# A change to a kernel

A Trainium2 kernel in raw Bass. Each change is traced through the code before it is run; then its result is given, and at the end why.

## The inputs

From the reference program:

~~~python
D_MODEL = 1024
BATCH = 1
SEQ = 256
DEPTH = 2
N_MIXERS = 2
N_GLA_LAYERS = (DEPTH + 1) // 2
N_ATTN_LAYERS = DEPTH // 2
GRID_W = 64
GLA_HEADS = 4
GLA_KEY_DIM = D_MODEL // 2
GLA_VAL_DIM = D_MODEL
GLA_DK = GLA_KEY_DIM // GLA_HEADS
GLA_DV = GLA_VAL_DIM // GLA_HEADS
GLA_GATE_RANK = 16
GLA_GATE_NORMALIZER = 16.0
GLA_CHUNK = 64
GLA_IN_DIM = 2 * GLA_KEY_DIM + 2 * GLA_VAL_DIM + 2 * GLA_GATE_RANK
ATTN_HEAD_DIM = 128
ATTN_Q_HEADS = D_MODEL // ATTN_HEAD_DIM
ATTN_KV_HEADS = 2
ATTN_GROUP = ATTN_Q_HEADS // ATTN_KV_HEADS
ATTN_QKV_DIM = (ATTN_Q_HEADS + 2 * ATTN_KV_HEADS) * ATTN_HEAD_DIM
QUERY_BLOCK = 128
ROPE_THETA = 10000.0
ROPE_PAIRS_PER_AXIS = ATTN_HEAD_DIM // 4
D_FF = 2816
CONV_WIDTH = 3
NORM_EPS = 1e-6
N_A = (DEPTH + 1) // 2
N_B = DEPTH // 2
WIDTH = 3 * D_MODEL // 2
LRU_HEADS = 12
LRU_BLOCK = WIDTH // LRU_HEADS
CONV_A = 4
CONV_B = 3
LRU_C = 8.0
_drawn_inputs = setup_inputs
def setup_inputs(seed=0):
    out = dict(first_inputs(seed))
    for name, value in second_inputs(seed + 1).items():
        if name != "x":
            out[name + "_2"] = value
    return out
def setup_inputs(seed=0):
    import zlib
    import numpy as np
    out = dict(_drawn_inputs(seed))
    spreads = {}
    factors = {'norm_mix': 3.498,
     'norm_ffn': 4.679,
     'gla_norm': 7.648,
     'attn_q_norm': 8.0,
     'attn_k_norm': 8.0,
     'ffn_b_conv': 4.774,
     'norm_g_2': 3.184,
     'a_conv_b_2': 9.587,
     'a_gate_b_2': 33.029,
     'final_g_2': 8.026}
    for name, (base, spread) in spreads.items():
        noise = np.random.default_rng([zlib.crc32(name.encode()), seed]).standard_normal(out[name].shape)
        drawn = base * np.exp(spread * noise) if base else spread * noise
        out[name] = __import__('jax').numpy.asarray(drawn.astype(out[name].dtype))
    for name, factor in factors.items():
        out[name] = (out[name] * factor).astype(out[name].dtype)
    return out
~~~

## The kernel

This version passes the check below. Parts that the changes do not touch are left out, as marked.

~~~python
import math
from contextlib import ExitStack
import numpy as np
import concourse.bass as bass
from concourse import mybir
P = 128
D = 1024
S = 256
T = S // P
KC = D // P
EPS = 1e-6
GLA_HEADS, GLA_DK, GLA_DV, GLA_RANK, CHUNK = 4, 128, 256, 16, 64
GLA_KEYS = GLA_HEADS * GLA_DK
GATE_NORM = 16.0
Q_HEADS, KV_HEADS, HD = 8, 2, 128
GROUP = Q_HEADS // KV_HEADS
D_FF = 2816
WIDTH = 1536
LRU_HEADS = WIDTH // P
LRU_C = 8.0
UNIT = 2048
RAW = 3
RING = 6
FFN_ITERS = D_FF // 256
LRU_ITERS = LRU_HEADS // 2
SC_ITERS = WIDTH // P
U_Q, U_K, U_V, U_G, U_GO = 0, 2, 4, 8, 12
U_FFN = [16, 59]
FFN_UNITS = 3 * FFN_ITERS
U_KV = U_FFN[0] + FFN_UNITS
U_AQ, U_AO = U_KV + 2, U_KV + 6
assert U_AO + 4 == U_FFN[1]
U_LRU = U_FFN[1] + FFN_UNITS
U_SC = U_LRU + 3 * LRU_ITERS
# ... lines 35 to 41 stand in the diff
C_GB = C_FFN[1] + 8 * D_FF // P
C_LCONV = C_GB + 2 * GLA_HEADS
C_LGB = C_LCONV + 5 * LRU_HEADS
C_LAM = C_LGB + 2 * LRU_HEADS
C_SCONV = C_LAM + LRU_HEADS
N_PAR = C_SCONV + 3 * SC_ITERS
R_FINAL, R_QN, R_KN = 0, D, D + HD
N_ROW = R_KN + HD
# ... lines 50 to 60 left out
def lru_plan():
# ... lines 62 to 67 left out
    assert u == U_SC
    return units
def up_unit(base, e, k):
    return base + k if e == 0 else base + 3 * e - 1 + k
# ... lines 72 to 77 stand in the diff
TURNED_BANKS = [(GEN["kv"] + 2) % 4, (GEN["kv"] + 3) % 4]
PAIRS = Q_HEADS // 2
STEPS = T * PAIRS
LRU_AHEAD = [([5], [6], [7]), ([8], [9], []), ([10], [11], [12]), ([13], [14], [15]), ([16], [17], [18]),
             ([], [], []), ([], [], [19])]
LRU_AHEAD = [[[U_LRU + u for u in units] for units in step] for step in LRU_AHEAD]
FREED = {"ffn0": 1, "mix1": 2, "ao": 3, "ffn1": 4, "lru": 5, "sc": 6, "final": 7}
LAYERS = ["ffn0", "mix1", "ffn1", "lru", "sc", "final"]
NTH = {n: i for i, n in enumerate(NORMS)}
HALVES = 2 * T
FRONT = {n: i + 2 * (i > 0) for i, n in enumerate(NORMS)}
HI = {n: (1 + KC) * i - (KC if i else 0) for i, n in enumerate(NORMS)}
# ... lines 90 to 98 left out
SUM_SC = 2 * (2 * FFN_ITERS - 1)
RMS = {"mix0": 0, "gla": 2, "k": 4, "q": 5}
ROOTS = ["ffn0", "mix1", "ffn1", "lru", "sc", "final"]
SUMS = {"mix0": 0, "gla": 4, "ffn0": 6, "mix1": 10, "ffn1": 14, "lru": 18, "sc": 22, "final": 26}
class Chain:
    def __init__(self, eng, sem):
        self.eng, self.sem, self.n, self.per, self.i = eng, sem, 0, 0, 0
# ... lines 106 to 112 left out
    def leave(self, trips):
        assert self.n - self.start == self.per, (self.n - self.start, self.per)
        self.n, self.per, self.i = self.start + self.per * trips, 0, 0
def two_block_kernel(nc, x_in, stream, par_in, row_in, wr_in, gup_in, gatew_in, rope_in, out):
# ... lines 117 to 119 left out
    with ctx:
        def sem(name):
            return ctx.enter_context(nc.semaphore(name))
        top = (nc.sbuf_base + 63) // 64 * 64
        def put(name, shape, dt=f32, at=None):
            nonlocal top
            offset = top if at is None else at
            if at is None:
                top += (4 * int(np.prod(shape[1:])) + 63) // 64 * 64
            return nc.alloc_sbuf_tensor_at(name, shape, dt, offset=offset)
        raw = put("raw", [P, RAW, UNIT])
        w_hi = put("w_hi", [P, RING, UNIT], f32r)
        w_lo = put("w_lo", [P, RING, UNIT], f32r)
        x = put("x", [P, T, D])
        hh = put("hh", [P, KC, 2, S], f32r)
        h_hi, h_lo = hh[:, :, 0, :], hh[:, :, 1, :]
        par = put("par", [P, N_PAR])
        row = put("row", [P, N_ROW])
        wr = put("wr", [P, KC, 2 * GLA_RANK])
        gup = put("gup", [RANKS, 2, GLA_KEYS], f32r)
        rope = put("rope", [P, T, 2, HD])
        ident = put("ident", [P, P])
        causal = put("causal", [P, T, P])
        chunk_on = put("chunk_on", [P, S])
        power = put("power", [P, 20])
# ... lines 145 to 150 stand in the diff
        xn = put("xn", [P, T, D])
        a_hi = put("a_hi", [P, 2, 2, S], f32r)
        a_lo = put("a_lo", [P, 2, 2, S], f32r)
        stage_at = top
        gatew_at = nc.sbuf_usable_end // 64 * 64 - 4 * LRU_HEADS * 2 * P
        gatew = put("gatew", [P, LRU_HEADS, 2 * P], at=gatew_at)
        def stage(at, end, *buffers):
            made = []
            for name, shape in buffers:
                made.append(put(name, shape, at=at))
                at += (4 * int(np.prod(shape[1:])) + 31) // 32 * 32
            assert at <= end, (buffers[0][0], at - end)
# ... lines 163 to 180 left out
        tabs, rtmp = stage(xn_at + 8 * D, stage_at, ("tabs", [P, 2, 2, T, HD]), ("rtmp", [P, D]))
        sq = put("sq", [P, D], at=xn_at)
        pt = put("pt", [P, 2, 2, S], at=xn_at)
        kn = put("kn", [P, T, KV_HEADS * HD], at=xn_at + 4 * D + 2 * D)
        pm = put("pm", [P, 2, 2, S], at=xn_at + 4 * D)
        xc, gg, rg, ig, ug, iu = stage(stage_at, gatew_at, *((n, [P, 2, S]) for n in ("xc", "gg", "rg", "ig", "ug", "iu")))
        xb, sgate, su, aa = stage(xn_at, xn_at + 4 * T * D, *((n, [P, 2, S]) for n in ("xb", "sgate", "su", "aa")))
        yy, actl = ig, iu
        pp, ct, sgs, ys, acts = stage(stage_at, gatew_at, *((n, [P, S]) for n in ("pp", "ct", "sgs", "ys", "acts")))
        ring = ctx.enter_context(nc.psum_tensor("ring", [P, 4, 512], f32))
        acc = ctx.enter_context(nc.psum_tensor("acc", [P, T, D], f32))
        x_loaded = [sem(f"x_loaded{t}") for t in range(T)]
# ... lines 193 to 199 stand in the diff
        hi_split = sem("hi_split")
        lo_split = sem("lo_split")
        used = sem("used")
        filled = sem("filled")
        ring_free = sem("ring_free")
        acc_free = [sem(f"acc_free{t}") for t in range(T)]
        sumsq = sem("sumsq")
# ... lines 207 to 212 stand in the diff
        h_front = sem("h_front")
        h_hi_ready = sem("h_hi_ready")
        h_lo_ready = sem("h_lo_ready")
        heads_hi_ready = sem("heads_hi_ready")
# ... lines 217 to 225 left out
        a_hi_ready, a_lo_ready = sem("a_hi_ready"), sem("a_lo_ready")
# ... lines 227 to 239 left out
        cross_ready, summed = sem("cross_ready"), sem("summed")
        ffn_conv = sem("ffn_conv")
        pp_ready = sem("pp_ready")
        branch_free = sem("branch_free")
        conv_ready = sem("conv_ready")
# ... lines 245 to 251 stand in the diff
                return ring[:, kc // 4, kc % 4 * P:(kc % 4 + n) * P]
            return acc[:, 1 if name == "turn" else t, kc * P:(kc + n) * P]
        def o_of(t, h):
            return ring[:, 2 * t + h // 2, h % 2 * GLA_DV:(h % 2 + 1) * GLA_DV]
        def copies(a):
            return a[:, :, :].rearrange("p k (c n) -> p k c n", c=COPIES)
        def z_of(d, h):
            return acc[:, d, h * S:(h + 1) * S]
        def squared(t):
            return sq if t == 0 else qr[:, 0, :]
        def heads_of(n):
            if n < PAIRS:
                where = acc[:, 0, n % 2 * 512:n % 2 * 512 + S]
# ... lines 265 to 269 left out
        def _(sp):
            def load(u, i=0, half=False):
                n = UNIT // 2 if half else UNIT
                src = stream[bass.ds(MOVED.get(u, u) + 3 * i, 1), :, 0:n].rearrange("o p n -> (o p) n")
                sp.dma_start(raw[:, u % RAW, 0:n], src).then_inc(raw_loaded[u % RAW], 16)
            for t in range(T):
                sp.dma_start(x[:, t, :], x_in[0, t * P:(t + 1) * P, :]).then_inc(x_loaded[t], 16)
            sp.dma_start(par[:, :], par_in).then_inc(consts_loaded, 16)
            sp.dma_start(wr[:, :, :], wr_in.rearrange("p (c n) -> p c n", c=KC)).then_inc(consts_loaded, 16)
# ... lines 279 to 283 left out
            def loads(first, end):
                whole = (end - first) // RAW
                with sp.Fori(0, whole) as i:
                    for k in range(RAW):
                        sp.wait_ge(lo_split, RAW * i + first + k - RAW + 1)
                        load(first + k, i)
                for u in range(first + RAW * whole, end):
                    sp.wait_ge(lo_split, u - RAW + 1)
                    load(u)
            first = RAW
            for base in U_FFN:
                end = base + FFN_UNITS - 5
                loads(first, end)
                for u in range(end, end + RAW):
                    sp.wait_ge(lo_split, u - RAW + 1)
# ... lines 299 to 314 stand in the diff
            own.mark(nc.gpsimd.memset(ident[:, :], 1.0))
            own.wait()
            nc.gpsimd.affine_select(out=ident[:, :], in_=ident[:, :], compare_op=ALU.is_equal, fill=0.0,
                                    base=0, pattern=[[-1, P]], channel_multiplier=1).then_inc(made, 1)
# ... lines 319 to 334 left out
            def rms_of_x(name):
                for t in range(T):
                    pool.wait_ge(sumsq, SUMS[name] + 2 * t + 1)
                    part = nc.gpsimd.tensor_scalar(half_mean[:, t:t + 1], stat[:, 2 * t:2 * t + 1], EPS, None, ALU.add)
                    if name in ROOTS:
                        part.then_inc(half_ready, 1)
# ... lines 341 to 343 left out
                    pool.wait_ge(sumsq, SUMS[name] + 2 * t + 2)
                    own.mark(nc.gpsimd.tensor_tensor(mean[:, t:t + 1], stat[:, 2 * t + 1:2 * t + 2], half_mean[:, t:t + 1], ALU.add))
                    own.wait()
                    nc.gpsimd.tensor_tensor(rstd[:, t:t + 1], mean[:, t:t + 1], power[:, t:t + 1], ALU.pow).then_inc(rms_ready, 1)
            rms_of_x("mix0")
            pool.dma_start(row[:, :], row_in.partition_broadcast(P)).then_inc(rows_loaded, 16)
            pool.dma_start(rope[:, :, :, :], rope_in.rearrange("p (t a n) -> p t a n", t=T, a=2)).then_inc(rows_loaded, 16)
            for t in range(T):
                pool.wait_ge(sumsq, SUMS["gla"] + t + 1)
# ... lines 353 to 369 left out
                pool.wait_ge(head_sumsq, t + 2)
                rms(Q_HEADS * t, Q_HEADS, HD, by=HD)
            rms_of_x("ffn1")
            pool.dma_start(gatew[:, :, :], gatew_in.rearrange("p (h n) -> p h n", h=LRU_HEADS)).then_inc(gatew_loaded, 16)
# ... lines 374 to 379 stand in the diff
            def split(u, i=0, half=False):
                n = UNIT // 2 if half else UNIT
                act.wait_ge(raw_loaded[u % RAW], 16 * (u // RAW + 1) + 16 * (RING // RAW) * i)
                if u >= RING:
                    act.wait_ge(used, u - RING + 1 + RING * i)
                nc.scalar.activation(w_hi[:, u % RING, 0:n], raw[:, u % RAW, 0:n], ACT.Copy).then_inc(hi_split, 1)
            def crossed(units, k):
                act.wait_ge(used, units)
                nc.scalar.activation(usum[:, k, :, :], ring[:, 2 * k:2 * k + 2, S:2 * S], ACT.Copy).then_inc(cross_ready, 1)
            def sums(t, name, halves=(0, 1)):
                for half in halves:
                    if name != "mix0":
# ... lines 392 to 397 stand in the diff
                n = T * ROOTS.index(name) + t
                act.wait_ge(half_ready, n + 1)
                act.wait_ge(sumsq, SUMS[name] + 2 * t + 2)
                nc.scalar.activation(root[:, n:n + 1], stat[:, 2 * t + 1:2 * t + 2], ACT.Sqrt, bias=half_mean[:, t:t + 1]).then_inc(root_ready, 1)
            def root_table(name):
                n = T * len(ROOTS) + ROOTS.index(name)
                nc.scalar.activation(root[:, n:n + 1], ident[:, 0:1], ACT.Sqrt)
            def high(name, t, kc):
                c = C_GAMMA[name] + kc
                return nc.scalar.activation(h_hi[:, kc, t * P:(t + 1) * P], turned_at(name, t, kc), ACT.Copy, scale=par[:, c:c + 1])
# ... lines 408 to 426 left out
            def late_boundary(name):
# ... lines 428 to 431 left out
                nc.scalar.activation(xn[:, 0, 512:D], x[:, 0, 512:D], ACT.Copy, scale=rstd[:, 0:1]).then_inc(xn_front, 1)
# ... lines 433 to 440 left out
            nc.scalar.activation(copies(wr_hi), wr[:, :, :].unsqueeze(2).to_broadcast([P, KC, COPIES, 2 * GLA_RANK]),
                                 ACT.Copy).then_inc(wr_hi_ready, 1)
# ... lines 443 to 447 left out
            nc.scalar.activation(lam_e[:, :], lam_p[:, :], ACT.Exp, scale=-1.0).then_inc(lam_ready, 1)
            split(2)
            act.wait_ge(gup_loaded, 16 * COPIES)
            nc.scalar.activation(gup[:, :, :], gup_raw[:, :, :], ACT.Copy).then_inc(gup_hi_ready, 1)
# ... lines 452 to 466 left out
            for d in range(2):
                nc.scalar.activation(lt[:, d, :, :], lt[:, d, :, :], ACT.Ln, bias=1.0).then_inc(soft_ready, 1)
            for u in range(5, 9):
                split(u)
            def exps(h):
# ... lines 472 to 474 left out
                nc.scalar.activation(ep[:, :, :], la[:, :, h, :], ACT.Exp, scale=1.0 / GATE_NORM).then_inc(exps_ready, 1)
                nc.scalar.activation(en[:, :, :], la[:, :, h, :], ACT.Exp, scale=-1.0 / GATE_NORM).then_inc(exps_ready, 1)
                nc.scalar.activation(ed[:, :, :], dd[:, :, :], ACT.Exp, scale=1.0 / GATE_NORM).then_inc(exps_ready, 1)
            exps(0)
            split(9)
            act.wait_ge(used, U_V + 4)
            for t in range(T):
                nc.scalar.activation(v[:, t, :], acc[:, t, :], ACT.Copy).then_inc(v_ready, 1)
# ... lines 483 to 487 left out
            act.wait_ge(used, U_G + 4)
            for t in range(T):
                nc.scalar.activation(sg[:, t, :], acc[:, t, :], ACT.Silu).then_inc(sg_ready, 1)
            for t in range(T):
                if t == 1:
                    split(16)
                for h in range(GLA_HEADS):
# ... lines 495 to 498 left out
                    own.mark(last) if h < GLA_HEADS - 1 else last.then_inc(sumsq, 1)
# ... lines 500 to 557 left out
            def squares(t, half):
# ... lines 559 to 567 left out
                at = slice(half * 512, (half + 1) * 512)
                nc.scalar.activation(squared(t)[:, at], acc[:, t, at], ACT.Square).then_inc(sq_ready, 1)
            def exps2(n):
# ... lines 571 to 575 left out
                for k in range(2):
                    h = 2 * j + k
                    nc.scalar.activation(pm[:, n % 2, k, :], ring[:, SCORE_BANKS[n % 2], k * S:(k + 1) * S], ACT.Exp,
                                         bias=nb[:, n % 2, k:k + 1], scale=rstd[:, Q_HEADS * t + h:Q_HEADS * t + h + 1],
                                         accum_out=sm[:, n % 2, k:k + 1]).then_inc(exp_ready, 1)
# ... lines 581 to 639 left out
            def branch_taken(j):
                act.wait_ge(used, LRU_UNIT["x", j] + 1)
                if j == 0:
                    nc.scalar.activation(xb[:, :, :], ring[:, 0:2, S:2 * S], ACT.Copy).then_inc(branch_crossed, 1)
                else:
                    act.wait_ge(conv_ready, j)
                    nc.scalar.activation(xb[:, :, :], ring[:, BRANCH_BANK, :].rearrange("p (k s) -> p k s", k=2),
                                         ACT.Copy).then_inc(branch_free, 1)
# ... lines 648 to 666 left out
            def tanhs(e):
# ... lines 668 to 670 left out
                for k in range(2):
                    h = 2 * e + k
                    nc.scalar.activation(ug[:, k, :], rg[:, k, :], ACT.Tanh, scale=sp4[:, h:h + 1]).then_inc(tanh_ready, 1)
            def lru_taps(j):
# ... lines 675 to 677 left out
                for k in range(2):
                    c = C_LCONV + 5 * (2 * j + k)
                    last = nc.scalar.activation(xc[:, k, :], xb[:, k, :], ACT.Identity,
                                                scale=par[:, c + 3:c + 4], bias=par[:, c + 4:c + 5])
                last.then_inc(taps_ready, 1)
            def decays(e):
                for k in range(2):
                    h = 2 * e + k
                    nc.scalar.activation(aa[:, k, :], rg[:, k, :], ACT.Exp, scale=sp8[:, h:h + 1]).then_inc(decay_ready, 1)
            def roots(e, parts=(slice(0, 2),)):
                act.wait_ge(tanh_ready, 2 * e + 2)
                for k in parts:
                    nc.scalar.activation(su[:, k, :], ug[:, k, :], ACT.Sqrt).then_inc(sqrt_ready, 1)
            def gated(j):
                act.wait_ge(used, LRU_UNIT["g", j] + 1)
                if j == 0:
                    nc.scalar.activation(gg[:, :, :], ring[:, 2:4, S:2 * S], ACT.Copy).then_inc(gate_crossed, 1)
# ... lines 695 to 700 left out
            def act_high(e):
                act.wait_ge(act_ready, STEP_LRU + e + 1)
                act.wait_ge(used, LRU_UNIT["d", e - 2] + 1 if e >= 2 else U_LRU)
                nc.scalar.activation(a_hi[:, e % 2, :, :], actl[:, :, :], ACT.Copy).then_inc(a_hi_ready, 1)
# ... lines 705 to 735 left out
            for k in range(2):
                act.wait_ge(act_ready, STEP_LRU + e + k + 1)
                if k == 0:
                    act.wait_ge(used, LRU_UNIT["d", e - 2] + 1)
                nc.scalar.activation(a_hi[:, e % 2, k, :], actl[:, k, :], ACT.Copy).then_inc(a_hi_ready, 1)
            late_boundary("sc")
            for u in range(U_SC + 2, U_SC + 4):
                split(u)
# ... lines 744 to 750 stand in the diff
                nc.scalar.activation(ct[:, :], pp[:, :], ACT.Identity, scale=par[:, bass.ds(c + 2, 1)], bias=0.0).then_inc(taps_ready, 1)
# ... lines 752 to 780 stand in the diff
            def split(u, i=0, half=False):
                n = UNIT // 2 if half else UNIT
                dve.wait_ge(hi_split, u + 1 + RING * i)
                nc.vector.tensor_tensor(w_lo[:, u % RING, 0:n], raw[:, u % RAW, 0:n], w_hi[:, u % RING, 0:n].bitcast(f32),
                                        ALU.subtract).then_inc(lo_split, 1)
            def split_half(u, half):
                at = slice(half * UNIT // 2, (half + 1) * UNIT // 2)
                dve.wait_ge(hi_split, u + 1)
                last = nc.vector.tensor_tensor(w_lo[:, u % RING, at], raw[:, u % RAW, at], w_hi[:, u % RING, at].bitcast(f32), ALU.subtract)
                own.mark(last) if half == 0 else last.then_inc(lo_split, 1)
            def inverted(name, t):
                n = T * ROOTS.index(name) + t
                dve.wait_ge(root_ready, n + 1)
                last = nc.vector.reciprocal(rstd[:, t:t + 1], root[:, n:n + 1])
# ... lines 795 to 800 stand in the diff
            def normed(name, t, half):
                if name in ROOTS:
                    if half == 0:
                        inverted(name, t)
                else:
                    dve.wait_ge(rms_ready, RMS[name] + t + 1)
                at = slice(half * 512, (half + 1) * 512)
                nc.vector.tensor_scalar(xn[:, t, at], x[:, t, at], rstd[:, t:t + 1], None, ALU.mult).then_inc(xn_ready, 1)
# ... lines 809 to 839 left out
            def residual(layer, units, t, halves=(0, 1)):
                for half in halves:
                    if (t, half) != (T - 1, 1):
                        dve.wait_ge(bank_done, (2 * T - 1) * (layer - 1) + 2 * t + half + 1)
                    else:
                        dve.wait_ge(used, units)
                    at = slice(half * 512, (half + 1) * 512)
                    nc.vector.tensor_tensor(x[:, t, at], acc[:, t, at], x[:, t, at], ALU.add).then_inc(
                        (half_added, acc_free[t])[half], 1)
# ... lines 849 to 876 left out
            def summing(units, k):
                dve.wait_ge(cross_ready, units)
                nc.vector.tensor_tensor(usum[:, k, :, :], ring[:, 2 * k:2 * k + 2, 0:S], usum[:, k, :, :],
                                        ALU.add).then_inc(summed, 1)
# ... lines 881 to 967 left out
            def differences(h):
                for d in range(2):
                    by_chunk = la[:, d, h, :].rearrange("p (c n) -> p c n", n=CHUNK)
                    end = by_chunk[:, :, CHUNK - 1:CHUNK] if d == 0 else by_chunk[:, :, 0:1]
# ... lines 972 to 1014 left out
            for t in range(T):
                dve.wait_ge(rms_ready, RMS["gla"] + t + 1)
                for h in range(GLA_HEADS):
                    at = slice(h * GLA_DV, (h + 1) * GLA_DV)
# ... lines 1019 to 1044 left out
            def ffn(n):
                B, C, J, M = U_FFN[n], C_FFN[n], STEP_FFN[n], SUM_FFN[n]
                def conv(e, i, k, alone=False):
                    dve.wait_ge(taps_ready, 2 * J + 2 * e + k + 1 + 4 * i)
                    for tap, out_at, in_at in ((0, slice(1, S), slice(0, S - 1)), (2, slice(0, S - 1), slice(1, S))):
                        for half in range(2):
                            c = C + 8 * (2 * e + k) + 4 * half + tap + 32 * i
                            lo = half * S
                            at = ring[:, 2, lo + in_at.start:lo + in_at.stop] if alone else usum[:, k, half, in_at]
# ... lines 1054 to 1134 left out
            for t in range(T):
                scale = rstd[:, 16 + t * KV_HEADS:16 + (t + 1) * KV_HEADS].unsqueeze(2).to_broadcast([P, KV_HEADS, HD])
# ... lines 1137 to 1279 left out
            def lru_gate(j):
                if j == 0:
                    dve.wait_ge(gate_crossed, 1)
                    nc.vector.tensor_tensor(gg[:, :, :], ring[:, 2:4, 0:S], gg[:, :, :], ALU.add).then_inc(gate_summed, 1)
# ... lines 1284 to 1290 left out
            def act_low(e):
                dve.wait_ge(a_hi_ready, STEP_LRU + e + 1)
                nc.vector.tensor_tensor(a_lo[:, e % 2, :, :], actl[:, :, :], a_hi[:, e % 2, :, :].bitcast(f32),
                                        ALU.subtract).then_inc(a_lo_ready, 1)
            for j in range(LRU_ITERS):
# ... lines 1296 to 1305 left out
                if j == LRU_ITERS - 1:
                    dve.wait_ge(act_ready, STEP_LRU + j)
                    dve.wait_ge(used, LRU_UNIT["d", e - 2] + 1)
                    nc.vector.tensor_copy(a_hi[:, e % 2, :, :], actl[:, :, :]).then_inc(a_hi_ready, 1)
# ... lines 1310 to 1329 left out
            for k in range(2):
                dve.wait_ge(a_hi_ready, STEP_LRU + e + k + 1)
# ... lines 1332 to 1338 left out
            def sc_step(e, i=0, splits=3):
                c = C_SCONV + 3 * e + 6 * i
                summing(SUM_SC + 2 * e + 1 + 4 * i, 0)
                dve.wait_ge(summed, SUM_SC + 2 * e + 1 + 4 * i)
                nc.vector.tensor_tensor(pp[:, :], usum[:, 0, 0, :], usum[:, 0, 1, :], ALU.mult).then_inc(pp_ready, 1)
                if splits:
                    split(U_SC + 4 + 3 * e, i, half=sc_half(U_SC + 4 + 3 * e))
                dve.wait_ge(taps_ready, 2 * STEP_LRU + LRU_ITERS + e + 1 + 2 * i)
                own.mark(nc.vector.scalar_tensor_tensor(out=ct[:, 1:S], in0=pp[:, 0:S - 1], scalar=par[:, bass.ds(c + 1, 1)],
                                                        in1=ct[:, 1:S], op0=ALU.mult, op1=ALU.add))
                own.wait()
                own.mark(nc.vector.scalar_tensor_tensor(out=ct[:, 2:S], in0=pp[:, 0:S - 2], scalar=par[:, bass.ds(c, 1)],
                                                        in1=ct[:, 2:S], op0=ALU.mult, op1=ALU.add))
                if splits:
                    summing(SUM_SC + 2 * e + 2 + 4 * i, 1)
                    dve.wait_ge(summed, SUM_SC + 2 * e + 2 + 4 * i)
                    branch = usum[:, 1, 0, :]
                else:
                    dve.wait_ge(gate_ready, STEP_SC + e)
                    branch = ring[:, 2, 0:S]
                own.wait()
                own.mark(nc.vector.tensor_tensor(ys[:, :], branch, ct[:, :], ALU.mult))
                dve.wait_ge(gate_ready, STEP_SC + e + 2 * i)
                own.wait()
                nc.vector.tensor_tensor(acts[:, :], ys[:, :], sgs[:, :], ALU.mult).then_inc(act_ready, 1)
# ... lines 1364 to 1389 stand in the diff
            h_parts, w_parts, a_parts = (h_hi, h_lo), (w_hi, w_lo), (a_hi, a_lo)
            def ready(u, i=0):
                pe.wait_ge(lo_split, u + 1 + RING * i)
            def bank(g, i=0):
# ... lines 1394 to 1425 left out
            def merged(u, k, i=0, done=None):
                ready(u, i)
                if done is not None:
                    pe.wait_ge(summed, done)
                for f in range(2):
                    for kc in range(KC):
                        lo = kc * 256 + f * P
                        nc.tensor.matmul(ring[:, 2 * k + f, :], w_hi[:, u % RING, lo:lo + P], hh[:, kc, :, :],
                                         start=kc == 0, stop=False, skip_group_check=True)
                    for kc in range(KC):
                        lo = kc * 256 + f * P
                        last = nc.tensor.matmul(ring[:, 2 * k + f, 0:S], w_lo[:, u % RING, lo:lo + P], h_hi[:, kc, :],
                                                start=False, stop=kc == KC - 1, skip_group_check=True)
                last.then_inc(used, 1)
            def first_pair(name, u, turn_at=(1, KC - 2)):
# ... lines 1441 to 1456 left out
                for k in range(2):
# ... lines 1458 to 1467 left out
                    last.then_inc(used, 1)
            def wide(u, b, i=0, g=None, free=None):
                ready(u, i)
                if free is not None:
                    pe.wait_ge(*free)
                if g is not None:
                    bank(g, i)
                slot = u % RING
                for f in range(2):
                    for kc in range(KC):
                        for n, (a, c) in enumerate(PARTS):
                            lo = kc * 256 + f * P
                            last = nc.tensor.matmul(ring[:, b, f * S:(f + 1) * S], w_parts[a][:, slot, lo:lo + P],
                                                    h_parts[c][:, kc, :], start=kc == 0 and n == 0,
                                                    stop=kc == KC - 1 and n == 2, skip_group_check=True)
                last.then_inc(used, 1)
            def tall(u, lhs, kcs, first, end, i=0, layer_ends=False, tiles=range(T), halves=(0, 1)):
                ready(u, i)
                slot = u % RING
                for t in tiles:
                    for half in halves:
                        for j, kc in enumerate(kcs):
                            for n, (a, c) in enumerate(PARTS):
                                last = nc.tensor.matmul(acc[:, t, half * 512:(half + 1) * 512], lhs(a, kc, t),
                                                        w_parts[c][:, slot, j * D + half * 512:j * D + (half + 1) * 512],
                                                        start=first and j == 0 and n == 0,
                                                        stop=end and j == len(kcs) - 1 and n == 2, skip_group_check=True)
                        if layer_ends and (t, half) != (T - 1, 1):
                            last.then_inc(bank_done, 1)
                if T - 1 in tiles and 1 in halves:
                    last.then_inc(used, 1)
# ... lines 1499 to 1600 left out
            for t in range(T):
                for h in range(GLA_HEADS):
                    if (t, h) == (0, 0):
                        pe.wait_ge(ring_free, GEN["att"] + 2 * GLA_HEADS)
                    at = slice(h * GLA_DV, (h + 1) * GLA_DV)
                    far = (1 - t) * P
                    nc.tensor.matmul(o_of(t, h), qT[:, h, t * P:(t + 1) * P], v[:, t, at], start=True, stop=False,
                                     skip_group_check=True)
# ... lines 1609 to 1624 left out
            def ffn(n, after):
# ... lines 1626 to 1632 left out
                def down(e, u, i=0, end=False, tiles=range(T), halves=(0, 1)):
                    pe.wait_ge(a_lo_ready, J + e + 1 + 2 * i)
                    tall(u, lambda a, kc, t: a_parts[a][:, e % 2, kc, t * P:(t + 1) * P], (0, 1), (e, i) == (0, 0), end, i,
                         layer_ends=end, tiles=tiles, halves=halves)
# ... lines 1637 to 1657 left out
            for t in range(T):
                g = GEN["kv"] + t
                bank(g)
                for rank, parts in enumerate((((0, 0), (0, 1)), ((1, 0),))):
                    if (t, rank) == (0, 1):
                        turn("mix1", 1)
                    for kc in range(KC):
                        (has_high, has_low_of)[rank]("mix1", t, kc)
                        at = slice(kc % 4 * 512, (kc % 4 + 1) * 512)
                        for a, c in parts:
                            last = nc.tensor.matmul(ring[:, g % 4, :], of_h(a, kc, t), w_parts[c][:, (U_KV + kc // 4) % RING, at],
                                                    start=(rank, kc, c) == (0, 0, 0), stop=rank == 1 and kc == KC - 1,
                                                    skip_group_check=True)
# ... lines 1671 to 1736 left out
            def pv(n):
                t, j = n // PAIRS, n % PAIRS
                pe.wait_ge(pt_ready, n + 1)
                if t == 0:
                    if n >= 2:
                        pe.wait_ge(o_free, n - 1)
                    else:
                        pe.wait_ge(acc_free[0], FREED["ao"])
# ... lines 1745 to 1752 left out
            def project_heads(t, n, halves=(0, 1)):
                if t:
                    pe.wait_ge(o_free, PAIRS + n + 1)
                if (t, n) == (1, 0):
                    pe.wait_ge(acc_free[1], FREED["ao"])
# ... lines 1758 to 1827 left out
            for j in range(LRU_ITERS + 2):
                if 1 <= j < LRU_ITERS:
                    wide(LRU_UNIT["x", j], BRANCH_BANK, free=(branch_free, j))
                    gates(j - 1)
                    wide(LRU_UNIT["g", j], GATE_BANK, free=(gate_free, j))
                if j == LRU_ITERS - 1:
                    gates(j)
                if j >= 2:
                    e = j - 2
                    if e < LRU_ITERS - 1:
                        pe.wait_ge(a_lo_ready, STEP_LRU + e + 1)
                        tall(LRU_UNIT["d", e], lambda a, kc, t: a_parts[a][:, e % 2, kc, t * P:(t + 1) * P], (0, 1), first=e == 0, end=False)
                    else:
                        last_tall(LRU_UNIT["d", e], e % 2, STEP_LRU + e)
# ... lines 1842 to 1853 stand in the diff
            sc_down(0, U_SC + 4)
            with pe.Fori(0, (SC_ITERS - 4) // 2) as i:
# ... lines 1856 to 1865 stand in the diff
    made = w.reshape(-1, rows // P, P, w.shape[1]).transpose(0, 2, 1, 3).reshape(-1, P, rows // P * w.shape[1])
    return list(np.pad(made, ((0, 0), (0, 0), (0, UNIT - made.shape[2]))))
def tiles(a, n=P):
    return np.asarray(a).reshape(-1, n).T
def weight_stream(w):
# ... lines 1871 to 1876 left out
    for first in (2 * GLA_KEYS, 2 * GLA_KEYS + D):
# ... lines 1878 to 1900 left out
    sc_in, sc_down = w["b_w_in_2"][0], tall_units(w["b_w_out_2"][0], P)
# ... lines 1902 to 1929 left out
    both = np.stack([np.concatenate([cos, cos], axis=1), np.concatenate([-sin, sin], axis=1)], axis=1)
# ... lines 1931 to 1959 left out
~~~

## The check

Each version is built for the chip and then run in the instruction-level simulator with its race detector on. The run must end, and the outputs must be finite and agree with the reference within bounds. A version can fail by a data race, a semaphore race, a deadlock, NaN or inf, wrong values, a read of memory that it has not written, or a refusal by the build. The simulator fills memory that was never written with NaN and refuses most reads of bytes that still belong to an earlier tile.

## Change 1, to the kernel above

~~~diff
--- before.py
+++ after.py
@@ -35,7 +35,7 @@
 UNITS = U_SC + 3 * SC_ITERS
 def sc_half(u):
     n = u - U_SC
-    return n == 3 * SC_ITERS - 1 or (n >= 2 and (n - 2) % 3 == 2)
+    return n >= 3 * SC_ITERS - 3 or (2 <= n < 3 * SC_ITERS - 5 and (n - 2) % 3 == 2)
 NORMS = ["mix0", "turn", "ffn0", "mix1", "ffn1", "lru", "sc"]
 C_GAMMA = {n: KC * i for i, n in enumerate(NORMS)}
 C_FFN = [KC * len(NORMS) + i * 8 * D_FF // P for i in range(2)]
@@ -72,6 +72,9 @@
 def ffn_unit(base, e, k):
     return up_unit(base, e, k) - (e == FFN_ITERS - 1)
 MOVED = {base + FFN_UNITS - 5 + n: base + FFN_UNITS - 5 + m for base in U_FFN for n, m in ((0, 1), (1, 2), (2, 0))}
+MOVED.update({UNITS - 5: UNITS - 4, UNITS - 4: UNITS - 3, UNITS - 3: UNITS - 5})
+def sc_unit(e, k):
+    return up_unit(U_SC, e, k) - (e == SC_ITERS - 1)
 LRU_UNIT = lru_plan()
 BRANCH_BANK, GATE_BANK, HEAD_BANKS = 0, 2, (1, 3)
 SCORE_BANKS = [GEN["kv"] % 4, (GEN["kv"] + 1) % 4]
@@ -145,6 +148,7 @@
         rt = put("rt", [RANKS, S], f32r)
         half_mean = put("half_mean", [P, T])
         root = put("root", [P, (T + 1) * len(ROOTS)])
+        last_mean = put("last_mean", [P, 1])
         stat, mean, rstd = (put(n, [P, 20]) for n in ("stat", "mean", "rstd"))
         sp4, sp8, lam_e, lam_s, lam_q, lam_p = (put(n, [P, LRU_HEADS]) for n in ("sp4", "sp8", "lam_e", "lam_s", "lam_q", "lam_p"))
         xn_at = top
@@ -193,7 +197,7 @@
         consts_loaded, gatew_loaded = sem("consts_loaded"), sem("gatew_loaded")
         rows_loaded = sem("rows_loaded")
         bank_done = sem("bank_done")
-        half_added = sem("half_added")
+        half_added, quarter_added = sem("half_added"), sem("quarter_added")
         gup_loaded, gup_hi_ready, gup_ready = (sem(n) for n in ("gup_loaded", "gup_hi_ready", "gup_ready"))
         wr_hi_ready, wr_lo_ready = sem("wr_hi_ready"), sem("wr_lo_ready")
         raw_loaded = [sem(f"raw_loaded{s}") for s in range(RAW)]
@@ -207,6 +211,7 @@
         head_sumsq = sem("head_sumsq")
         rms_ready = sem("rms_ready")
         half_ready, root_ready, inverse_ready = sem("half_ready"), sem("root_ready"), sem("inverse_ready")
+        final_inverse, weighted = sem("final_inverse"), sem("weighted")
         xn_ready = sem("xn_ready")
         xn_front = sem("xn_front")
         x_turned = sem("x_turned")
@@ -245,7 +250,7 @@
         gate_free = sem("gate_free")
         branch_crossed, gate_crossed, gate_summed = sem("branch_crossed"), sem("gate_crossed"), sem("gate_summed")
         branch_used = sem("branch_used")
-        out_ready, out_stored = sem("out_ready"), sem("out_stored")
+        out_ready, out_stored = [sem(f"out_ready{n}") for n in range(2 * T)], sem("out_stored")
         act_own, dve_own, pool_own = sem("act_own"), sem("dve_own"), sem("pool_own")
         def turned_at(name, t, kc, n=1):
             if (name, t) == ("turn", 1):
@@ -299,16 +304,18 @@
                     load(u)
                 first = end + RAW
             loads(first, U_SC + 2)
-            with sp.Fori(0, SC_ITERS - 1) as i:
+            with sp.Fori(0, SC_ITERS - 3) as i:
                 for k in range(RAW):
                     sp.wait_ge(lo_split, RAW * i + U_SC + 2 + k - RAW + 1)
                     load(U_SC + 2 + k, i, half=k == 2)
-            sp.wait_ge(lo_split, UNITS - RAW)
-            load(UNITS - 1, half=True)
-            for t in range(T):
-                sp.wait_ge(out_ready, t + 1)
-                sp.dma_start(out[0, t * P:(t + 1) * P, :], xn[:, t, :]).then_inc(out_stored, 16)
-            sp.wait_ge(out_stored, 16 * T)
+            for u in range(U_SC + 2 + RAW * (SC_ITERS - 3), UNITS):
+                sp.wait_ge(lo_split, u - RAW + 1)
+                load(u, half=sc_half(u))
+            for t, half in ((0, 1), (0, 0), (1, 1), (1, 0)):
+                at = slice(half * 512, (half + 1) * 512)
+                sp.wait_ge(out_ready[2 * t + half], 1)
+                sp.dma_start(out[0, t * P:(t + 1) * P, at], xn[:, t, at]).then_inc(out_stored, 16)
+            sp.wait_ge(out_stored, 16 * 2 * T)
         @block.gpsimd
         def _(pool):
             own = Chain(pool, pool_own)
@@ -374,6 +381,9 @@
             rms_of_x("lru")
             rms_of_x("sc")
             rms_of_x("final")
+            pool.wait_ge(half_ready, T * len(ROOTS))
+            pool.wait_ge(sumsq, SUMS["final"] + 2 * T)
+            nc.gpsimd.tensor_tensor(last_mean[:, :], half_mean[:, T - 1:T], stat[:, 2 * T - 1:2 * T], ALU.add).then_inc(half_ready, 1)
         @block.scalar
         def _(act):
             own = Chain(act, act_own)
@@ -392,6 +402,8 @@
                         act.wait_ge(*((half_added, T * LAYERS.index(name) + t + 1), (acc_free[t], FREED[name]))[half])
                     at = slice(half * 512, (half + 1) * 512)
                     squared_x = rtmp[:, at] if (name, t) == ("ffn1", 0) else xn[:, t, at]
+                    if name == "final":
+                        squared_x = raw[:, t, UNIT // 2 + half * 512:UNIT // 2 + (half + 1) * 512]
                     nc.scalar.activation(squared_x, x[:, t, at], ACT.Square, scale=D ** -0.5,
                                          accum_out=stat[:, 2 * t + half:2 * t + half + 1]).then_inc(sumsq, 1)
             def rooted(name, t):
@@ -744,7 +756,7 @@
             split(U_SC + 4, half=True)
             def sc_step(e, i=0, splits=3, first=False):
                 c = C_SCONV + 3 * e + 6 * i
-                crossed(up_unit(U_SC, e, 0) + 1 + 6 * i, 0)
+                crossed(sc_unit(e, 0) + 1 + 6 * i, 0)
                 if splits and not first:
                     split(U_SC + 5 + 3 * e, i, half=sc_half(U_SC + 5 + 3 * e))
                 act.wait_ge(pp_ready, e + 1 + 2 * i)
@@ -752,29 +764,49 @@
                 if first:
                     split(U_SC + 5 + 3 * e, i, half=sc_half(U_SC + 5 + 3 * e))
                 if splits:
-                    crossed(up_unit(U_SC, e, 1) + 1 + 6 * i, 1)
+                    crossed(sc_unit(e, 1) + 1 + 6 * i, 1)
                     act.wait_ge(summed, SUM_SC + 2 * e + 2 + 4 * i)
                     gate = usum[:, 1, 1, :]
                 else:
-                    act.wait_ge(used, up_unit(U_SC, e, 1) + 1)
+                    act.wait_ge(used, sc_unit(e, 1) + 1)
                     gate = ring[:, 2, S:2 * S]
                 nc.scalar.activation(sgs[:, :], gate, ACT.Silu).then_inc(gate_ready, 1)
                 act.wait_ge(act_ready, STEP_SC + e + 1 + 2 * i)
-                act.wait_ge(used, U_SC + 3 * e - 1 + 6 * i)
-                nc.scalar.activation(a_hi[:, e % 2, 0, :], acts[:, :], ACT.Copy).then_inc(a_hi_ready, 1)
+                if splits:
+                    act.wait_ge(used, U_SC + 3 * e - 1 + 6 * i)
+                nc.scalar.activation(a_hi[:, e % 2, 0 if splits else 1, :], acts[:, :], ACT.Copy).then_inc(a_hi_ready, 1)
                 for k in range(1, splits):
                     split(U_SC + 5 + 3 * e + k, i, half=sc_half(U_SC + 5 + 3 * e + k))
             sc_step(0, first=True)
-            with act.Fori(0, (SC_ITERS - 4) // 2) as i:
+            with act.Fori(0, (SC_ITERS - 6) // 2) as i:
                 for e in (1, 2):
                     sc_step(e, i)
-            sc_step(SC_ITERS - 3)
+            for e in range(SC_ITERS - 5, SC_ITERS - 2):
+                sc_step(e)
             sc_step(SC_ITERS - 2, splits=1)
             sc_step(SC_ITERS - 1, splits=0)
             root_table("final")
-            for t in range(T):
-                sums(t, "final")
-                rooted("final", t)
+            def squared_quarter(q):
+                at = slice(512 + 256 * q, 768 + 256 * q)
+                act.wait_ge(*((quarter_added, 1), (acc_free[T - 1], FREED["final"]))[q])
+                nc.scalar.activation(raw[:, T - 1, UNIT // 2 + 512 + 256 * q:UNIT // 2 + 768 + 256 * q], x[:, T - 1, at], ACT.Square,
+                                     scale=D ** -0.5, accum_out=stat[:, 2 * T - 1 + q:2 * T + q]).then_inc(sumsq, 1)
+            def scaled(t, half):
+                at = slice(half * 512, (half + 1) * 512)
+                act.wait_ge(final_inverse, t + 1)
+                act.wait_ge(weighted, T * t + 1)
+                nc.scalar.activation(xn[:, t, at], xn[:, t, at], ACT.Copy, scale=rstd[:, t:t + 1]).then_inc(out_ready[2 * t + half], 1)
+            sums(0, "final")
+            rooted("final", 0)
+            sums(1, "final", (0,))
+            scaled(0, 0)
+            for q in range(2):
+                squared_quarter(q)
+            n = T * ROOTS.index("final") + T - 1
+            act.wait_ge(half_ready, n + 2)
+            act.wait_ge(sumsq, SUMS["final"] + 2 * T + 1)
+            nc.scalar.activation(root[:, n:n + 1], stat[:, 2 * T:2 * T + 1], ACT.Sqrt, bias=last_mean[:, :]).then_inc(root_ready, 1)
+            scaled(1, 0)
         @block.vector
         def _(dve):
             own = Chain(dve, dve_own)
@@ -795,6 +827,9 @@
                 if (name, t) == ("sc", 0):
                     last.then_inc(inverse_ready, 1)
                     dve.wait_ge(inverse_ready, 1)
+                elif name == "final":
+                    last.then_inc(final_inverse, 1)
+                    dve.wait_ge(final_inverse, t + 1)
                 else:
                     own.mark(last)
                     own.wait()
@@ -1364,26 +1399,48 @@
                 if splits:
                     split(U_SC + 5 + 3 * e, i, half=sc_half(U_SC + 5 + 3 * e))
                 dve.wait_ge(a_hi_ready, STEP_SC + e + 1 + 2 * i)
-                nc.vector.tensor_tensor(a_lo[:, e % 2, 0, :], acts[:, :], a_hi[:, e % 2, 0, :].bitcast(f32),
+                k = 0 if splits else 1
+                nc.vector.tensor_tensor(a_lo[:, e % 2, k, :], acts[:, :], a_hi[:, e % 2, k, :].bitcast(f32),
                                         ALU.subtract).then_inc(a_lo_ready, 1)
                 if splits == 3:
                     split(U_SC + 6 + 3 * e, i, half=sc_half(U_SC + 6 + 3 * e))
             sc_step(0)
-            with dve.Fori(0, (SC_ITERS - 4) // 2) as i:
+            with dve.Fori(0, (SC_ITERS - 6) // 2) as i:
                 own.enter(6, i)
                 for e in (1, 2):
                     sc_step(e, i)
-            own.leave((SC_ITERS - 4) // 2)
-            sc_step(SC_ITERS - 3)
+            own.leave((SC_ITERS - 6) // 2)
+            for e in range(SC_ITERS - 5, SC_ITERS - 2):
+                sc_step(e)
             sc_step(SC_ITERS - 2, splits=1)
             sc_step(SC_ITERS - 1, splits=0)
-            for t in range(T):
-                residual(6, UNITS, t)
+            def weigh(t, half):
+                at = slice(half * 512, (half + 1) * 512)
+                dve.wait_ge(*((half_added, T * LAYERS.index("final") + t + 1), (acc_free[t], FREED["final"]))[half])
+                nc.vector.tensor_tensor(xn[:, t, at], x[:, t, at], row[:, R_FINAL + half * 512:R_FINAL + (half + 1) * 512],
+                                        ALU.mult).then_inc(weighted, 1)
+            last_half = slice(512, D)
+            residual(6, UNITS, 0)
             dve.wait_ge(rows_loaded, 32)
-            for t in range(T):
-                inverted("final", t)
-                nc.vector.scalar_tensor_tensor(out=xn[:, t, :], in0=x[:, t, :], scalar=rstd[:, t:t + 1],
-                                               in1=row[:, R_FINAL:R_FINAL + D], op0=ALU.mult, op1=ALU.mult).then_inc(out_ready, 1)
+            weigh(0, 0)
+            residual(6, UNITS, 1, (0,))
+            weigh(0, 1)
+            inverted("final", 0)
+            dve.wait_ge(weighted, 2)
+            nc.vector.tensor_scalar(xn[:, 0, last_half], xn[:, 0, last_half], rstd[:, 0:1], None, ALU.mult).then_inc(out_ready[1], 1)
+            for q in range(2):
+                at = slice(512 + 256 * q, 768 + 256 * q)
+                if q == 0:
+                    dve.wait_ge(bank_done, (2 * T - 1) * 5 + 2 * T)
+                else:
+                    dve.wait_ge(used, UNITS)
+                nc.vector.tensor_tensor(x[:, 1, at], acc[:, 1, at], x[:, 1, at], ALU.add).then_inc((quarter_added, acc_free[1])[q], 1)
+            weigh(1, 0)
+            inverted("final", 1)
+            dve.wait_ge(quarter_added, 1)
+            dve.wait_ge(acc_free[1], FREED["final"])
+            nc.vector.scalar_tensor_tensor(out=xn[:, 1, last_half], in0=x[:, 1, last_half], scalar=rstd[:, 1:2],
+                                           in1=row[:, R_FINAL + 512:R_FINAL + D], op0=ALU.mult, op1=ALU.mult).then_inc(out_ready[3], 1)
         @block.tensor
         def _(pe):
             PARTS = ((0, 0), (0, 1), (1, 0))
@@ -1842,12 +1899,22 @@
             def sc_up(e, i=0):
                 for k in range(2):
                     if (e, k) == (SC_ITERS - 1, 1):
-                        wide(up_unit(U_SC, e, k), 2, free=(summed, SUM_SC + 2 * e))
+                        wide(sc_unit(e, k), 2, free=(summed, SUM_SC + 2 * e))
                     else:
-                        merged(up_unit(U_SC, e, k), k, i, done=SUM_SC + 2 * e + k - 1 + 4 * i)
-            def sc_down(e, u, i=0, end=False):
+                        merged(sc_unit(e, k), k, i, done=SUM_SC + 2 * e + k - 1 + 4 * i)
+            def sc_down(e, u, i=0, tiles=range(T), halves=(0, 1)):
+                end = e == SC_ITERS - 1
                 pe.wait_ge(a_lo_ready, STEP_SC + e + 1 + 2 * i)
-                tall(u, lambda a, kc, t: a_parts[a][:, e % 2, 0, t * P:(t + 1) * P], (0,), (e, i) == (0, 0), end, i, layer_ends=end)
+                tall(u, lambda a, kc, t: a_parts[a][:, e % 2, 1 if end else 0, t * P:(t + 1) * P], (0,), (e, i) == (0, 0), end, i,
+                     layer_ends=end, tiles=tiles, halves=halves)
+            def sc_last_half():
+                e, u, t = SC_ITERS - 1, UNITS - 1, T - 1
+                for q in range(2):
+                    at = slice(512 + 256 * q, 768 + 256 * q)
+                    for n, (a, c) in enumerate(PARTS):
+                        last = nc.tensor.matmul(acc[:, t, at], a_parts[a][:, e % 2, 1, t * P:(t + 1) * P], w_parts[c][:, u % RING, at],
+                                                start=False, stop=n == 2, skip_group_check=True)
+                    last.then_inc(*((bank_done, 1), (used, 1))[q])
             turn("sc", 0)
             first_pair("sc", U_SC, turn_at=(0, 4))
             sc_up(1)
@@ -1856,10 +1923,18 @@
                 for e in (2, 3):
                     sc_up(e, i)
                     sc_down(e - 1, U_SC + 3 * e + 1, i)
-            for e in (SC_ITERS - 2, SC_ITERS - 1):
-                sc_up(e)
-                sc_down(e - 1, U_SC + 3 * e + 1)
-            sc_down(SC_ITERS - 1, UNITS - 1, end=True)
+            e = SC_ITERS - 1
+            sc_up(e - 1)
+            sc_up(e)
+            sc_down(e - 2, UNITS - 3, tiles=(0,))
+            sc_down(e - 2, UNITS - 3, tiles=(1,), halves=(0,))
+            sc_down(e - 1, UNITS - 2, tiles=(0,))
+            sc_down(e, UNITS - 1, tiles=(0,))
+            sc_down(e - 1, UNITS - 2, tiles=(1,), halves=(0,))
+            sc_down(e, UNITS - 1, tiles=(1,), halves=(0,))
+            sc_down(e - 2, UNITS - 3, tiles=(1,), halves=(1,))
+            sc_down(e - 1, UNITS - 2, tiles=(1,), halves=(1,))
+            sc_last_half()
 def wide_unit(w, columns):
     return w[:, columns].reshape(KC, P, 256).transpose(1, 0, 2).reshape(P, UNIT)
 def tall_units(w, rows):
~~~

### Trace

1. Hunks in order.
- `sc_half`: half-width units are now n >= 33 and the downs below n = 31.
- `MOVED`, `sc_unit`: stream positions 31, 32, 33 are permuted; the last up units move one earlier.
- `last_mean`: a new [P,1] buffer.
- Semaphores: `quarter_added`, `final_inverse`, `weighted`, and `out_ready` becomes four.
- SP: 9 loop trips, a seven-unit tail, four half-tile stores.
- Pool: one extra add into `last_mean`.
- ACT: final squares go to the upper halves of `raw`; the loop has 3 trips; e = 11 uses `a_hi[:, 1, 1]`; the final norm is split.
- DVE: the matching loop, `a_lo`, `weigh`, and a quartered residual.
- PE: `sc_up(11)` moves ahead of `sc_down(9)`, the downs are split by tile and half, and `sc_last_half` is added.

2. Unit numbering, with U_SC = 110, UNITS = 146, n = u - 110. `up_unit` gives e = 10 units 29, 30 and e = 11 units 32, 33; `sc_unit` moves e = 11 to 31, 32. Down 9 is at `UNITS - 3` = 33, down 10 at 34, down 11 at 35. `MOVED` maps 31 to stream 32, 32 to 33, and 33 to 31, where down 9 was. In `sc_half`, 31 and 32 are full, while 28, 33, 34 and 35 are half. The data and widths agree.

3. SP loads. Nine trips cover n = 2 to 28, with k = 2 giving half units 4, 7, ..., 28. The tail loads 29 to 35 with `sc_half`. Loading 34 waits for `lo_split` of 31, whose slot it overwrites (144 % 3 = 0 = 141 % 3). Nothing is skipped.

4. Splits. ACT at e = 1, i = 0 makes 8, 9, 10 (10 half); at e = 2, i = 2 it makes 23, 24, 25; then e = 7 makes 26 to 28, e = 8 makes 29 to 31, e = 9 makes 32 to 34, e = 10 makes 35. DVE is one unit behind: e = 9 makes 31, 32, 33, and e = 10 makes 34, 35. The widths match on both engines. Three trips cover e = 1 to 6, and three marks per step give the 6 of `own.enter(6, i)`.

5. Could the early `sc_up(11)` deadlock? PE needs `lo_split` of 31 and 32, which come in DVE step 9, and step 9 needs only ups 26, 27. Then `merged(141, 0)` waits `summed` SUM_SC + 21, the first sum of e = 10, and `wide(142, 2)` waits SUM_SC + 22, its second sum; `splits=1` is true, so both are made. ACT splitting 34 waits `used` >= U_SC + 29, given by down 8 in the unchanged PE loop's fourth trip. Splitting 35 waits U_SC + 30, from unit 29. No cycle is found.

6. Activation slots. Down 9 reads `[1, 0]` and down 10 reads `[0, 0]`. Down 11 would have reused `[1, 0]` before down 9 ended, but both engines now write `[1, 1]`, and `sc_down` selects index 1 when `end`. `sc_last_half` also reads index 1. Dropping the `used` wait for e = 11 exposes only the LRU readers of `[1, 1]`, which precede U_SC in PE order and are covered by earlier `used` waits on ACT.

7. Does `used` still count units in order? `tall` increments only if tile 1 and half 1 are included: down 9's last call gives U_SC + 34, down 10's gives U_SC + 35, and q = 1 of `sc_last_half` gives UNITS. `bank_done` starts the layer at 15: tile 0 gives 16 and 17, tile 1 half 0 gives 18, and q = 0 gives 19. DVE waits 16, 17, 18 and `(2 * T - 1) * 5 + 2 * T` = 19. The counts match.

8. Scratch in `raw`. Columns 1024 on of slots 0 and 1 last held units 31 and 32. Both splits end before PE consumes those units, and the squares follow `half_added` from a residual that waited on PE. Units 34 and 35 load columns 0:1024 only. Disjoint.

9. Final sums. `sumsq` runs 27, 28, 29, 30, 31. Pool's `half_ready` reaches 11 and 12, then it waits 12 and `sumsq` 30 and adds `stat[:, 3]`, giving 13. ACT waits 13 and 31 and roots `stat[:, 4]` with bias `last_mean`, all written. `root_ready` reaches 12, which `inverted("final", 1)` awaits. EPS enters once, through `half_mean`.

10. Output. `weighted` counts 1, 2, 3 for (0,0), (0,1), (1,0); ACT waits 1 and 3, DVE waits 2. ACT and DVE write different halves of `xn`, and `rstd` is covered by `final_inverse` 1 and 2. Each `out_ready` is incremented once and stored once, with 64 on `out_stored`. These are ordered. `last_mean` adds 64 bytes; the space total cannot be formed from the printed lines.

11. The quarters in PSUM. `acc` is [P, 2, 1024] fp32, so `acc[:, 1, 512:1024]` is 2048 bytes, exactly one bank. PE writes columns 512:768, then `last.then_inc(*((bank_done, 1), (used, 1))[q])` raises `bank_done` to 19, and PE goes straight on to three matmuls into columns 768:1024 with no wait. DVE passes `dve.wait_ge(bank_done, (2 * T - 1) * 5 + 2 * T)` and reads `acc[:, 1, 512:768]`. Does any line order that read against the q = 1 writes? PE waits on nothing from DVE inside `sc_last_half`, and DVE waits `used` >= UNITS only for q = 1. So a VectorE read and TensorE writes to one bank, on the same 128 partitions, are unordered.

12. Do disjoint columns excuse it? The Trainium skill's PSUM page says they do not: two engines on one bank and quadrant collide even at different addresses, the hardware does not stall, and readers mostly get wrong data. By contrast the earlier final residual used one semaphore step per 512-column bank, with the last bank on `used`. The e = 11 step also has DVE wait `gate_ready` before reading `ring[:, 2, 0:S]`, after ACT has read the other half of bank 2. The quarter split is the changed place where this separation is lost.

13. Could timing hide it? DVE may arrive late, after `weigh(0, 1)`, `inverted("final", 0)` and a scaling. But PE has downs 9 and 10 for that half to run after `bank_done` 18, so DVE may well already be waiting at 19. Either way no semaphore establishes the order.

14. Weighing. The reordering, counts, scratch and output path close. The one open fault is the DVE read of quarter 0 while PE writes quarter 1 of the same bank. The forecast is a PSUM bank conflict reported as a data race; what remains uncertain is whether the detector flags accesses with disjoint bytes.

Verdict before the run: it fails with a data race (chance of passing: 24 in 100).

### Result

The version failed with a data race.

~~~text
PsumBankConflict: PSUM bank conflict (core 0): DVE READ(acc) and the earlier PE WRITE(acc) both use PSUM bank 7, partitions 0-31, and nothing orders them: the earlier instruction is PE instruction #4772 and engine DVE is only synchronized with PE instructions through #4769.
Prior Instruction I-7832 :  PE Matmult out=[dt.float32@acc_set+1792:[[2048, 128], [1, 256]]] in=[dt.float32r@w_hi_50_set+2816:[[12288, 128], [1, 256]], dt.float32r@a_lo_78_set+896:[[1024, 128], [1, 128]]] start_tensor_calc=False stop_tensor_calc=True tile_size=(128, 128) tile_position=(0, 0)  update:S[used]++1
Current Instruction I-3536 : DVE TensorTensor wait:S[bank_done]>=19 out=[dt.float32@x_52_set+1536:[[2048, 128], [1, 256]]] in=[dt.float32@acc_set+1536:[[2048, 128], [1, 256]], dt.float32@x_52_set+1536:[[2048, 128], [1, 256]]] op=AluOpType.add  update:S[quarter_added]++1
~~~

## Trying a fix

Step 11 found it: DVE I-3536, released by `bank_done` 19, reads `acc` in bank 7 unordered with PE I-7832, the last q = 1 matmul. The read needs `used` >= UNITS; waiting there holds PE nowhere. No other printed read shows this slip.

~~~diff
--- before.py
+++ after.py
@@ -1431,8 +1431,5 @@
             for q in range(2):
                 at = slice(512 + 256 * q, 768 + 256 * q)
-                if q == 0:
-                    dve.wait_ge(bank_done, (2 * T - 1) * 5 + 2 * T)
-                else:
-                    dve.wait_ge(used, UNITS)
+                dve.wait_ge(used, UNITS)
                 nc.vector.tensor_tensor(x[:, 1, at], acc[:, 1, at], x[:, 1, at], ALU.add).then_inc((quarter_added, acc_free[1])[q], 1)
             weigh(1, 0)
~~~

The last q = 1 matmul raises `used` to UNITS, so both quarter reads now follow every PE write to bank 7, and the quartered add, square and sum remain. PE waits on nothing that DVE does later, so no cycle arises. The unwaited `bank_done` 19 follows 18 in PE order and is harmless. The remaining risk is a later fault in the split final norm, whose counts close in the printed code. Chance of passing: 88 in 100.

The patched version passed the check.

The run bears out the wait: with both quarter reads behind `used` at UNITS, the check passes. It was not run on a chip. The patch cures the fault in the program itself, since the reads now follow every matmul of that bank. It gives up the overlap of the quarter 0 add with the q = 1 matmuls, leaving the step of `bank_done` to 19 without a waiter. The split add, squares and sum stay.

## Why change 1 failed

The deciding rule is in the Trainium skill's PSUM page: accesses by two engines must be kept apart by bank and quadrant, not by address. Before the change, `residual` gave every half its own bank, and the last bank's read waited for `used`, raised by its last matmul.

The fault could also show on a chip: the page measured TensorE writes against VectorE reads at disjoint columns raising `PSUM_COLLISION`, with colliding reads mostly wrong. Whether the two overlap in time on a chip was not run.

The trace in hindsight. Step 11 decided it, and step 12 supplied the rule that disjoint columns do not excuse the pair. One sentence of step 10 is false as written: ACT and DVE do not write only different halves of `xn`, since `weigh(0, 0)` and `weigh(1, 0)` on DVE write the first halves that ACT's `scaled` then rewrites in place. The `weighted` waits of 1 and 3 order those pairs, so the step's conclusion stands. The result settles the doubt in step 14: the checker does flag accesses to disjoint bytes of one bank. Step 6 rests partly on LRU lines left out, and step 10 forms no space total; the patched version built and passed with both unchanged. The trace named no second fault, and the patched version showed none.

To carry over. When a PSUM evacuation is split finer than a 2 KiB bank so that it can start early, check that every access by another engine to the same bank and quadrant is ordered before the read or after it, even at other columns.
